# A change to a kernel

A Trainium2 kernel in Tile. Each change is traced through the code before it is run; then its result is given, and at the end why.

## The inputs

From the reference program:

~~~python
D_MODEL = 2048
BATCH = 1
SEQ = 512
DEPTH = 1
ATTN_HEADS = 8
QK_NOPE_DIM = 128
QK_ROPE_DIM = 64
QK_HEAD_DIM = QK_NOPE_DIM + QK_ROPE_DIM
V_HEAD_DIM = 128
Q_LORA_RANK = 512
KV_LORA_RANK = 512
ATTN_WIDTH = ATTN_HEADS * V_HEAD_DIM
ROPE_THETA = 10000.0
Q_BLOCK = 128
LRU_WIDTH = D_MODEL - ATTN_WIDTH
LRU_BLOCKS = 8
LRU_BLOCK_DIM = LRU_WIDTH // LRU_BLOCKS
LRU_C = 8.0
CONV_WIDTH = 4
CONV_LEFT = 2
N_DIRS = 2
D_FF = 4 * D_MODEL
LN_EPS = 1e-5
RMS_EPS = 1e-6
DEEPNORM_ALPHA = (2.0 * DEPTH) ** 0.25
DEEPNORM_BETA = (8.0 * DEPTH) ** -0.25
IN_WIDTH = Q_LORA_RANK + KV_LORA_RANK + QK_ROPE_DIM + 2 * LRU_WIDTH
SPLIT_POINTS = (
    Q_LORA_RANK,
    Q_LORA_RANK + KV_LORA_RANK,
    Q_LORA_RANK + KV_LORA_RANK + QK_ROPE_DIM,
    Q_LORA_RANK + KV_LORA_RANK + QK_ROPE_DIM + LRU_WIDTH,
)
kernel_name = 'bidir_hybrid_mla_rglru_deepnorm'
_first_inputs = setup_inputs
_narrow_inputs = setup_inputs
~~~

The reference program's inputs, by name, type and shape:

~~~text
x: float32 [1, 512, 2048]
positions: int32 [1, 512]
ln_in_g: float32 [2048]
ln_in_b: float32 [2048]
w_in: float32 [1, 2048, 3136]
q_norm_g: float32 [1, 512]
kv_norm_g: float32 [1, 512]
w_uq: float32 [1, 512, 1536]
w_ukv: float32 [1, 512, 2048]
conv_w: float32 [1, 4, 1024]
conv_b: float32 [1, 1024]
rg_w_a: float32 [1, 2, 8, 128, 128]
rg_b_a: float32 [1, 2, 8, 128]
rg_w_i: float32 [1, 2, 8, 128, 128]
rg_b_i: float32 [1, 2, 8, 128]
rg_lambda: float32 [1, 2, 1024]
w_out: float32 [1, 2048, 2048]
ln1_g: float32 [1, 2048]
ln1_b: float32 [1, 2048]
w_up: float32 [1, 2048, 8192]
w_down: float32 [1, 8192, 2048]
ln2_g: float32 [1, 2048]
ln2_b: float32 [1, 2048]
~~~

## The kernel

This version passes the check below.

~~~python
import math
import numpy as np
import concourse.bass as bass
import concourse.tile as tile
from concourse import mybir
from concourse.masks import make_identity
F32 = mybir.dt.float32
F32R = mybir.dt.float32r
I32 = mybir.dt.int32
AF = mybir.ActivationFunctionType
ALU = mybir.AluOpType
AX = mybir.AxisListType.X
PSUM = bass.MemoryType.PSUM
DRAM = bass.MemoryType.DRAM
P = 128
S = 512
D = 2048
KT = D // P
DFF = 8192
NH = 8
LRU = 1024
ALPHA = 2.0 ** 0.25
SCALE = 192.0 ** -0.5
LN_EPS = 1e-5
RMS_EPS = 1e-6
_VECS = [("ln_in_g", 16), ("ln_in_b", 16), ("q_norm_g", 4), ("kv_norm_g", 4), ("conv_w", 32),
         ("conv_b", 8), ("rg_b_a", 16), ("rg_b_i", 16), ("rg_lambda", 16), ("ln1_g", 16),
         ("ln1_b", 16), ("ln2_g", 16), ("ln2_b", 16)]
_COL = {}
_n = 0
for _name, _w in _VECS:
    _COL[_name] = _n
    _n += _w
NVEC = _n
NCONST = 4
PO1, PO2 = 100, 100
XL0, CKV0, KPE0, CQ0, GL0 = 0, 8, 12, 13, 17
def body(tc, x, pos, vecs, consts, w_in, w_uq, w_kn, w_v, w_rg, w_out, w_up, w_down, out):
    nc = tc.nc
    V, A, T, G = nc.vector, nc.scalar, nc.tensor, nc.gpsimd
    class pool:
        def __init__(self, name, side="left", bufs=1, space=None):
            kw = dict(space=space) if space is not None else dict(side=side)
            self.cm = tc.tile_pool(name=name, bufs=bufs, **kw)
            self.p = self.cm.__enter__()
            self.tile = self.p.tile
        def free(self):
            self.cm.__exit__(None, None, None)
    def free(p):
        p.free()
    dram = pool("dram", space=DRAM)
    ps = pool("ps", space=PSUM)
    cp = pool("const")
    wr = pool("wring")
    h_dram = dram.tile([KT, P, S], F32, name="h_dram")
    h1_dram = dram.tile([KT, P, S], F32, name="h1_dram")
    u_dram = [dram.tile([P, 8, 8, S // 2], F32, name=f"u_dram{c}") for c in range(4)]
    vec = cp.tile([P, NVEC], F32, name="vec")
    nc.sync.dma_start(out=vec, in_=vecs)
    con = cp.tile([P, NCONST], F32, name="con")
    nc.sync.dma_start(out=con, in_=consts)
    ident = cp.tile([P, P], F32, name="ident")
    make_identity(nc, ident)
    ones = cp.tile([P, P], F32, name="ones")
    V.memset(ones, 1.0)
    mhalf = cp.tile([P, 4], F32, name="mhalf")
    V.memset(mhalf, -0.5)
    def col(name, k):
        c = _COL[name] + k
        return vec[:, c:c + 1]
    def slab(src, w=1024, dst=None):
        with tc.high_priority(offset=PO1):
            return slab_(src, w, dst)
    def slab_(src, w, dst):
        raw = wr.tile([P, 1024], F32, tag="raw", name="raw", bufs=3)
        nc.sync.dma_start(out=raw[:, :w], in_=src)
        if dst is None:
            hi = wr.tile([P, 1024], F32R, tag="whi", name="whi", bufs=3)
            lo = wr.tile([P, 1024], F32R, tag="wlo", name="wlo", bufs=2)
        else:
            hi, lo = dst
        A.activation(hi[:, :w], raw[:, :w], AF.Copy)
        V.tensor_tensor(out=lo[:, :w], in0=raw[:, :w], in1=hi[:, :w].bitcast(F32), op=ALU.subtract)
        return hi, lo
    def mm3(acc, wh, wl, xh, xl, first, last):
        T.matmul(acc, wh, xh, start=first, stop=False)
        T.matmul(acc, wh, xl, start=False, stop=False)
        T.matmul(acc, wl, xh, start=False, stop=last)
    def linear(slabs, xh, xl, kts, loaded=None):
        acc = ps.tile([P, S], F32, tag="mm", name="mm", bufs=3)
        n = len(kts)
        per = 8
        for s0 in range(0, n, per):
            m = min(per, n - s0)
            wh, wl = loaded[s0 // per] if loaded else slab(slabs[kts[s0] // per], m * P)
            for j in range(m):
                kt = kts[s0 + j]
                mm3(acc, wh[:, j * P:(j + 1) * P], wl[:, j * P:(j + 1) * P], xh[kt], xl[kt],
                    s0 + j == 0, s0 + j == n - 1)
        return acc
    def split(f, hi, lo):
        A.activation(hi, f, AF.Copy)
        V.tensor_tensor(out=lo, in0=f, in1=hi.bitcast(F32), op=ALU.subtract)
    def stats_add(f, stats, j):
        tr = ps.tile([P, 4, P], F32, tag="tr", name="tr", bufs=3)
        for t in range(4):
            T.transpose(out=tr[:, t, :], in_=f[:, t * P:(t + 1) * P], identity=ident)
        for t in range(4):
            V.bn_stats(out=stats[:, t, j, :], in_=tr[:, t, :])
    def to_tokens(f, stats, j):
        tr = ps.tile([P, 4, P], F32, tag="tr", name="tr", bufs=3)
        for t in range(4):
            T.transpose(out=tr[:, t, :], in_=f[:, t * P:(t + 1) * P], identity=ident)
        for t in range(4):
            V.bn_stats(out=stats[:, t, j, :], in_=tr[:, t, :])
        A.activation(f, tr.rearrange("p a b -> p (a b)"), AF.Copy)
    def normalise(R, stats, sp, then):
        mv = aggr(stats, KT, sp)
        rs = rsqrt_cols(mv[:, :, 1], LN_EPS, sp)
        nb = sp.tile([P, 4], F32, name="nb")
        V.scalar_tensor_tensor(out=nb, in0=mv[:, :, 0], scalar=-1.0, in1=rs, op0=ALU.mult, op1=ALU.mult)
        for g in range(0, KT, 4):
            for t in range(4):
                v = R[:, g:g + 4, t, :]
                if t % 2 or g > 0:
                    V.tensor_scalar(out=v, in0=v, scalar1=mv[:, t, 0:1], scalar2=rs[:, t:t + 1],
                                    op0=ALU.subtract, op1=ALU.mult)
                else:
                    A.activation(v, v, AF.Identity, scale=rs[:, t:t + 1], bias=nb[:, t:t + 1])
            for k in range(g, g + 4):
                then(k)
    def affine(k, f, gname, bname):
        tf = to_features(f)
        if k % 2:
            A.activation(f, tf, AF.Identity, scale=col(gname, k), bias=col(bname, k))
        else:
            V.tensor_scalar(out=f, in0=tf, scalar1=col(gname, k), scalar2=col(bname, k),
                            op0=ALU.mult, op1=ALU.add)
    def to_features(f):
        tr = ps.tile([P, 4, P], F32, tag="tr", name="trb", bufs=3)
        for t in range(4):
            T.transpose(out=tr[:, t, :], in_=f[:, t * P:(t + 1) * P], identity=ident)
        return tr.rearrange("p a b -> p (a b)")
    def rsqrt_cols(var, eps, sp):
        ve = sp.tile([P, 4], F32, name="ve")
        V.tensor_scalar(out=ve, in0=var, scalar1=eps, scalar2=None, op0=ALU.add)
        rs = sp.tile([P, 4], F32, name="rs")
        G.tensor_tensor(out=rs, in0=ve, in1=mhalf, op=ALU.pow)
        return rs
    def bcast(c4, sp):
        bc = ps.tile([P, S], F32, tag="tr", name="bc", bufs=3)
        for t in range(4):
            dg = sp.tile([P, P], F32, tag="dg", name="dg", bufs=2)
            V.tensor_scalar(out=dg, in0=ident, scalar1=c4[:, t:t + 1], scalar2=None, op0=ALU.mult)
            T.matmul(bc[:, t * P:(t + 1) * P], ones, dg, start=True, stop=True)
        return bc
    def aggr(stats, n, sp):
        mv = sp.tile([P, 4, 2], F32, name="mv")
        for t in range(4):
            V.bn_aggr(out=mv[:, t, :], in_=stats[:, t, :n, :])
        return mv
    cn_p = pool("cn")
    lat = {n: cn_p.tile([P, 4, S], F32R, name=n) for n in ("cqh", "cql", "ckh", "ckl")}
    cqh, cql, ckh, ckl = ([lat[n][:, k] for k in range(4)] for n in ("cqh", "cql", "ckh", "ckl"))
    ctab = cn_p.tile([P, S], F32, name="ctab")
    stab = cn_p.tile([P, S], F32, name="stab")
    KA = cn_p.tile([P, S], F32R, name="KA")
    KB = cn_p.tile([P, S], F32R, name="KB")
    yl_p = pool("yl", "right")
    ylru = [yl_p.tile([P, S], F32, name=f"ylru{k}") for k in range(8)]
    h_p = pool("h", "right")
    hh = [h_p.tile([P, S], F32R, name=f"hh{k}") for k in range(KT)]
    hl = [h_p.tile([P, S], F32R, name=f"hl{k}") for k in range(KT)]
    ORDER = "x0 k0 k1 x1 k2 k3 x2 p0 q0 x3 q1 q2 x4 q3 g0 x5 g1 g2 x6 g3 x7 g4 g5 g6 g7".split()
    BASE = {"x": XL0, "k": CKV0, "p": KPE0, "q": CQ0, "g": GL0}
    order_n = [BASE[w[0]] + int(w[1]) for w in ORDER]
    HS = S // 2
    st_p = pool("start", "right")
    xt = [st_p.tile([P, D], F32, name=f"x{t}") for t in range(4)]
    def x_load(t):
        for c in range(2):
            nc.sync.dma_start(out=xt[t][:, c * 1024:(c + 1) * 1024],
                              in_=x[t * P:(t + 1) * P, c * 1024:(c + 1) * 1024])
    NG = 3
    spare = [tuple(lat[n][:, 2 * g:2 * g + 2].rearrange("p a b -> p (a b)") for n in nn)
             for nn in (("cqh", "cql"), ("ckh", "ckl")) for g in range(2)]
    sl = {}
    def g_slab(n, hf):
        m = order_n[n]
        sl[n, hf] = slab_(w_in[2 * m + hf], 1024, None if hf == 0 and n < 2 else spare.pop(0))
    x_load(0)
    x_load(1)
    for n in range(NG):
        g_slab(n, 0)
    x_load(2)
    for n in range(NG):
        g_slab(n, 1)
    x_load(3)
    for th in range(2):
        for t in (2 * th, 2 * th + 1):
            st = st_p.tile([P, 4, 6], F32, name="st", bufs=2)
            for c in range(4):
                V.bn_stats(out=st[:, c, :], in_=xt[t][:, c * S:(c + 1) * S])
            mv = st_p.tile([P, 2], F32, name="mvx", bufs=2)
            V.bn_aggr(out=mv, in_=st)
            ve = st_p.tile([P, 1], F32, name="vex", bufs=2)
            V.tensor_scalar(out=ve, in0=mv[:, 1:2], scalar1=LN_EPS, scalar2=None, op0=ALU.add)
            rs = st_p.tile([P, 1], F32, name="rsx", bufs=2)
            G.tensor_tensor(out=rs, in0=ve, in1=mhalf[:, 0:1], op=ALU.pow)
            for c in range(2):
                v = xt[t][:, c * 1024:(c + 1) * 1024]
                V.tensor_scalar(out=v, in0=v, scalar1=mv[:, 0:1], scalar2=rs,
                                op0=ALU.subtract, op1=ALU.mult)
        hs = slice(th * HS, (th + 1) * HS)
        for k in range(KT):
            tr = ps.tile([P, 2, P], F32, tag="tr", name="trx", bufs=3)
            for t in range(2):
                T.transpose(out=tr[:, t, :], in_=xt[2 * th + t][:, k * P:(k + 1) * P], identity=ident)
            hf = st_p.tile([P, HS], F32, name="hf", bufs=16)
            A.activation(hf, tr.rearrange("p a b -> p (a b)"), AF.Identity,
                         scale=col("ln_in_g", k), bias=col("ln_in_b", k))
            split(hf, hh[k][:, hs], hl[k][:, hs])
            nc.sync.dma_start(out=h_dram[k][:, hs], in_=hf)
    zpre = {}
    zacc = [ps.tile([P, S], F32, tag="mm", name="mm", bufs=3) for _ in range(NG)]
    for th in range(2):
        hs = slice(th * HS, (th + 1) * HS)
        for hf in range(2):
            for j in range(8):
                k = 8 * hf + j
                ws = slice(j * P, (j + 1) * P)
                for n in range(NG):
                    wh, wl = sl[n, hf]
                    o = zacc[n][:, hs]
                    T.matmul(o, wh[:, ws], hh[k][:, hs], start=th == 0 and k == 0, stop=False)
                    T.matmul(o, wh[:, ws], hl[k][:, hs], start=False, stop=False)
                    T.matmul(o, wl[:, ws], hh[k][:, hs], start=False, stop=th == 1 and k == KT - 1)
    for n in range(NG):
        zpre[order_n[n]] = zacc[n]
    free(st_p)
    wk = pool("work", "right")
    posi = wk.tile([P, S], I32, tag="gelu", name="posi", bufs=2)
    nc.sync.dma_start(out=posi, in_=pos)
    ang = wk.tile([P, S], F32, tag="a2", name="ang", bufs=2)
    V.tensor_copy(out=ang, in_=posi)
    V.tensor_scalar(out=ang, in0=ang, scalar1=con[:, 0:1], scalar2=None, op0=ALU.mult)
    nrd = wk.tile([P, S], F32, tag="hb", name="nrd", bufs=2)
    MAGIC = 12582912.0
    V.tensor_scalar(out=nrd, in0=ang, scalar1=1.0 / (2 * math.pi), scalar2=MAGIC,
                    op0=ALU.mult, op1=ALU.add)
    V.tensor_scalar(out=nrd, in0=nrd, scalar1=-MAGIC, scalar2=None, op0=ALU.add)
    c1, c2 = 6.25, 0.033203125
    c3 = 2 * math.pi - c1 - c2
    for c in (c1, c2, c3):
        V.scalar_tensor_tensor(out=ang, in0=nrd, scalar=-c, in1=ang, op0=ALU.mult, op1=ALU.add)
    V.tensor_scalar(out=ang, in0=ang, scalar1=3.1415925, scalar2=-3.1415925,
                    op0=ALU.min, op1=ALU.max)
    A.activation(nrd, ang, AF.Abs)
    A.activation(stab, ang, AF.Sin)
    A.activation(ctab, nrd, AF.Sin, scale=-1.0, bias=con[:, 2:3])
    V.tensor_scalar(out=stab, in0=stab, scalar1=con[:, 1:2], scalar2=None, op0=ALU.mult)
    def rotary(acc, o, wp):
        z = wp.tile([P, S], F32, tag="rz", name="rz")
        A.activation(z, acc, AF.Copy)
        zs = wp.tile([P, S], F32, tag="rzs", name="rzs")
        for q in range(4):
            nc.sync.dma_start(out=zs[q * 32:(q + 1) * 32], in_=z[(q ^ 1) * 32:(q ^ 1) * 32 + 32])
        V.tensor_tensor(out=z, in0=z, in1=ctab, op=ALU.mult)
        V.tensor_tensor(out=zs, in0=zs, in1=stab, op=ALU.mult)
        V.tensor_tensor(out=o, in0=z, in1=zs, op=ALU.add)
    lamv = vec[:, _COL["rg_lambda"]:_COL["rg_lambda"] + 16]
    sp_ = {n: cp.tile([P, 16], F32, name="sp_" + n) for n in "abcde"}
    V.tensor_scalar(out=sp_["a"], in0=lamv, scalar1=-1.0, scalar2=None, op0=ALU.mult)
    V.tensor_tensor(out=sp_["b"], in0=sp_["a"], in1=lamv, op=ALU.min)
    V.tensor_scalar(out=sp_["a"], in0=sp_["a"], scalar1=0.0, scalar2=None, op0=ALU.max)
    V.memset(sp_["c"], math.e)
    G.tensor_tensor(out=sp_["d"], in0=sp_["c"], in1=sp_["b"], op=ALU.pow)
    V.tensor_scalar(out=sp_["b"], in0=sp_["d"], scalar1=2.0, scalar2=None, op0=ALU.add)
    V.reciprocal(out=sp_["b"], in_=sp_["b"])
    V.tensor_tensor(out=sp_["b"], in0=sp_["d"], in1=sp_["b"], op=ALU.mult)
    V.tensor_tensor(out=sp_["c"], in0=sp_["b"], in1=sp_["b"], op=ALU.mult)
    V.memset(sp_["d"], 1.0 / 19)
    for m in (17, 15, 13, 11, 9, 7, 5, 3, 1):
        V.tensor_tensor(out=sp_["d"], in0=sp_["d"], in1=sp_["c"], op=ALU.mult)
        V.tensor_scalar(out=sp_["d"], in0=sp_["d"], scalar1=1.0 / m, scalar2=None, op0=ALU.add)
    V.tensor_tensor(out=sp_["d"], in0=sp_["d"], in1=sp_["b"], op=ALU.mult)
    V.scalar_tensor_tensor(out=sp_["a"], in0=sp_["d"], scalar=2.0, in1=sp_["a"],
                           op0=ALU.mult, op1=ALU.add)
    sp8 = cp.tile([P, 16], F32, name="sp8")
    V.tensor_scalar(out=sp8, in0=sp_["a"], scalar1=8.0, scalar2=None, op0=ALU.mult)
    sp8n = cp.tile([P, 16], F32, name="sp8n")
    V.tensor_scalar(out=sp8n, in0=sp_["a"], scalar1=-8.0, scalar2=None, op0=ALU.mult)
    zslabs = {}
    def z_load(n):
        zslabs[n] = [slab(w_in[2 * n]), slab(w_in[2 * n + 1])]
    def z_tile(n):
        if n in zpre:
            return zpre.pop(n)
        return linear([w_in[2 * n], w_in[2 * n + 1]], hh, hl, range(KT))
    xps = {}
    def lru_in(b):
        acc = z_tile(XL0 + b)
        xp = wk.tile([P, S + 4], F32, tag="xp", name="xp", bufs=2)
        V.memset(xp[:, 0:2], 0.0)
        V.memset(xp[:, S + 2:S + 4], 0.0)
        A.activation(xp[:, 2:S + 2], acc, AF.Copy)
        xps[b] = xp
    def lru_block(b):
        xp = xps.pop(b)
        xc = wk.tile([P, S], F32, tag="xc", name="xc", bufs=2)
        V.tensor_scalar(out=xc, in0=xp[:, 0:S], scalar1=col("conv_w", b), scalar2=None, op0=ALU.mult)
        for tap in range(1, 4):
            V.scalar_tensor_tensor(out=xc, in0=xp[:, tap:tap + S], scalar=col("conv_w", tap * 8 + b),
                                   in1=xc, op0=ALU.mult, op1=ALU.add)
        V.tensor_scalar(out=xc, in0=xc, scalar1=col("conv_b", b), scalar2=None, op0=ALU.add)
        xh = wk.tile([P, S], F32R, tag="xch", name="xch")
        xl = wk.tile([P, S], F32R, tag="xcl", name="xcl")
        split(xc, xh, xl)
        wh, wl = slab(w_rg[b], 512)
        r, i, a = {}, {}, {}
        for d in range(2):
            for g, (dst, bn) in enumerate(((r, "rg_b_a"), (i, "rg_b_i"))):
                gp = ps.tile([P, S], F32, tag="sc", name="gp", bufs=2)
                j = (2 * d + g) * P
                mm3(gp, wh[:, j:j + P], wl[:, j:j + P], xh, xl, True, True)
                dst[d] = wk.tile([P, S], F32, tag="ri"[g], name="ri", bufs=2)
                A.activation(dst[d], gp, AF.Sigmoid, bias=col(bn, d * 8 + b))
        th = {}
        for d in range(2):
            V.tensor_tensor(out=i[d], in0=i[d], in1=xc, op=ALU.mult)
            th[d] = wk.tile([P, S], F32, tag="th", name="th", bufs=2)
            A.activation(th[d], r[d], AF.Tanh, scale=sp8[:, d * 8 + b:d * 8 + b + 1])
        for d in range(2):
            a[d] = r[d]
            A.activation(a[d], r[d], AF.Exp, scale=sp8n[:, d * 8 + b:d * 8 + b + 1])
        hd = {}
        for d in range(2):
            a2 = wk.tile([P, S], F32, tag="a2", name="a2", bufs=2)
            A.activation(a2, a[d], AF.Square)
            V.scalar_tensor_tensor(out=th[d], in0=a2, scalar=1.0, in1=th[d], op0=ALU.add, op1=ALU.mult)
        for d in range(2):
            A.activation(th[d], th[d], AF.Sqrt)
            V.tensor_tensor(out=i[d], in0=i[d], in1=th[d], op=ALU.mult)
            hd[d] = ylru[b] if d == 0 else wk.tile([P, S], F32, tag="hb", name="hb", bufs=2)
            if d == 0:
                V.tensor_tensor_scan(out=hd[d], data0=a[d], data1=i[d], initial=0.0,
                                     op0=ALU.mult, op1=ALU.add)
            else:
                V.tensor_tensor_scan(out=hd[d][:, ::-1], data0=a[d][:, ::-1], data1=i[d][:, ::-1],
                                     initial=0.0, op0=ALU.mult, op1=ALU.add)
        V.tensor_tensor(out=ylru[b], in0=hd[0], in1=hd[1], op=ALU.add)
    craw = {}
    def latent_in(n0, k, who):
        if k == 0:
            craw[who] = [wk.tile([P, 4, 4, 6], F32, tag="cst", name="cst")]
        acc = z_tile(n0 + k)
        c = wk.tile([P, S], F32, tag=f"craw{k}", name="craw")
        A.activation(c, acc, AF.Copy)
        stats_add(c, craw[who][0], k)
        craw[who].append(c)
    def latent_norm(who, gname, ch, cl):
        st, raw = craw[who][0], craw[who][1:]
        mv = aggr(st, 4, wk)
        ms = wk.tile([P, 4], F32, tag="ms", name="msq")
        V.tensor_tensor(out=ms, in0=mv[:, :, 0], in1=mv[:, :, 0], op=ALU.mult)
        V.tensor_tensor(out=ms, in0=ms, in1=mv[:, :, 1], op=ALU.add)
        rs = rsqrt_cols(ms, RMS_EPS, wk)
        bc = bcast(rs, wk)
        for k in range(4):
            V.scalar_tensor_tensor(out=raw[k], in0=raw[k], scalar=col(gname, k), in1=bc,
                                   op0=ALU.mult, op1=ALU.mult)
            split(raw[k], ch[k], cl[k])
    def gate_in(b):
        acc = z_tile(GL0 + b)
        g = wk.tile([P, S], F32, tag="gelu", name="gelu", bufs=2)
        A.activation(g, acc, AF.Gelu_apprx_tanh)
        V.tensor_tensor(out=ylru[b], in0=g, in1=ylru[b], op=ALU.mult)
    pend = []
    for step, what in enumerate(ORDER):
        c, k = what[0], int(what[1])
        if c == "x":
            lru_in(k)
            pend.append((step + 2, k))
        elif c == "k":
            latent_in(CKV0, k, "k")
            if k == 3:
                latent_norm("k", "kv_norm_g", ckh, ckl)
        elif c == "q":
            latent_in(CQ0, k, "q")
            if k == 3:
                latent_norm("q", "q_norm_g", cqh, cql)
        elif c == "p":
            ko = wk.tile([P, S], F32, tag="ko", name="ko")
            rotary(z_tile(KPE0), ko, wk)
            split(ko, KA, KB)
        else:
            gate_in(k)
        while pend and pend[0][0] <= step:
            lru_block(pend.pop(0)[1])
    free(wk)
    free(h_p)
    ya_p = pool("ya", "right")
    yah = [ya_p.tile([P, S], F32R, name=f"yah{k}") for k in range(8)]
    yal = [ya_p.tile([P, S], F32R, name=f"yal{k}") for k in range(8)]
    at = pool("attn", "right")
    def v_pair(hp):
        vh = at.tile([P, 4, 256], F32R, tag="vh", name="vh", bufs=2)
        vl = at.tile([P, 4, 256], F32R, tag="vl", name="vl", bufs=2)
        wh, wl = slab(w_v[hp])
        for t in range(0, 4, 2):
            acc = ps.tile([P, S], F32, tag="mm", name="mmv", bufs=3)
            for u in range(2):
                sl = slice((t + u) * P, (t + u + 1) * P)
                o = acc[:, u * 256:(u + 1) * 256]
                for k in range(4):
                    ws = slice(k * 256, (k + 1) * 256)
                    T.matmul(o, ckh[k][:, sl], wh[:, ws], start=(k == 0 and u == 0), stop=False)
                    T.matmul(o, ckl[k][:, sl], wh[:, ws], start=False, stop=False)
                    T.matmul(o, ckh[k][:, sl], wl[:, ws], start=False, stop=(k == 3 and u == 1))
            split(acc, vh[:, t:t + 2, :].rearrange("p a b -> p (a b)"),
                  vl[:, t:t + 2, :].rearrange("p a b -> p (a b)"))
        return vh, vl
    vs, Qs, qk, pqs = {}, {}, {}, {}
    def q_pe(hp):
        acc = linear([w_uq[8 + hp]], cqh, cql, range(4))
        qo = at.tile([P, S], F32, tag="f", name="qo", bufs=2)
        rotary(acc, qo, at)
        for u in range(2):
            q = at.tile([P, S], F32R, tag="Q", name="Q", bufs=4)
            a0, b0 = u * 64, (1 - u) * 64
            A.activation(q[a0:a0 + 64], qo[a0:a0 + 64], AF.Copy)
            V.tensor_tensor(out=q[b0:b0 + 64], in0=qo[a0:a0 + 64],
                            in1=q[a0:a0 + 64].bitcast(F32), op=ALU.subtract)
            Qs[2 * hp + u] = q
    def proj(hd):
        ops = []
        for wsrc, xh, xl in ((w_uq[hd], cqh, cql), (w_kn[hd], ckh, ckl)):
            acc = linear([wsrc], xh, xl, range(4))
            hi = at.tile([P, S], F32R, tag="qkh", name="qkh", bufs=4)
            lo = at.tile([P, S], F32R, tag="qkl", name="qkl", bufs=4)
            A.activation(hi, acc, AF.Copy)
            V.tensor_tensor(out=lo, in0=acc, in1=hi.bitcast(F32), op=ALU.subtract)
            ops += [hi, lo]
        qk[hd] = ops
    def scores(hd):
        qh, ql, kh, kl = qk.pop(hd)
        Q = Qs.pop(hd)
        pq = []
        for t in range(4):
            sl = slice(t * P, (t + 1) * P)
            sc = ps.tile([P, S], F32, tag="sc", name="scr", bufs=2)
            T.matmul(sc, qh[:, sl], kh, start=True, stop=False)
            T.matmul(sc, qh[:, sl], kl, start=False, stop=False)
            T.matmul(sc, ql[:, sl], kh, start=False, stop=False)
            T.matmul(sc, Q[:, sl], KA, start=False, stop=False)
            T.matmul(sc, Q[:, sl], KB, start=False, stop=True)
            mx = at.tile([P, 1], F32, tag="mx", name="mx", bufs=4)
            V.reduce_max(out=mx, in_=sc, axis=AX)
            nm = at.tile([P, 1], F32, tag="nm", name="nm", bufs=4)
            V.tensor_scalar(out=nm, in0=mx, scalar1=-SCALE, scalar2=None, op0=ALU.mult)
            p = at.tile([P, S], F32, tag="p", name="p", bufs=8)
            sm = at.tile([P, 1], F32, tag="sm", name="sm", bufs=4)
            A.activation(p, sc, AF.Exp, bias=nm, scale=SCALE, accum_out=sm)
            rc = at.tile([P, 1], F32, tag="rc", name="rc", bufs=4)
            V.reciprocal(out=rc, in_=sm)
            V.tensor_scalar(out=p, in0=p, scalar1=rc, scalar2=None, op0=ALU.mult)
            pq.append(p)
        pqs[hd] = pq
    def weighted(hd):
        vh, vl = vs[hd // 2]
        vo = (hd % 2) * P
        pq = pqs.pop(hd)
        pth, ptl = [], []
        for kt in range(4):
            tr = ps.tile([P, S], F32, tag="tr", name="trp", bufs=3)
            for t in range(4):
                T.transpose(out=tr[:, t * P:(t + 1) * P], in_=pq[t][:, kt * P:(kt + 1) * P],
                            identity=ident)
            pth.append(at.tile([P, S], F32R, tag="pth", name="pth", bufs=5))
            ptl.append(at.tile([P, S], F32R, tag="ptl", name="ptl", bufs=5))
            split(tr, pth[kt], ptl[kt])
        acc = ps.tile([P, S], F32, tag="mm", name="mmo", bufs=3)
        for kt in range(4):
            mm3(acc, vh[:, kt, vo:vo + P], vl[:, kt, vo:vo + P], pth[kt], ptl[kt],
                kt == 0, kt == 3)
        split(acc, yah[hd], yal[hd])
    def prep(hd):
        if hd < NH:
            proj(hd)
            if hd % 2 == 0:
                q_pe(hd // 2)
                vs[hd // 2] = v_pair(hd // 2)
    prep(0)
    scores(0)
    prep(1)
    for hd in range(NH):
        if hd + 1 < NH:
            scores(hd + 1)
        weighted(hd)
        prep(hd + 2)
    free(at)
    free(cn_p)
    ta_p = pool("topsA")
    oph, opf, opl = {}, {}, {}
    def op_tiles(p, names):
        for n in names:
            oph[n] = p.tile([P, 8, HS], F32R, name=n + "h")
            opf[n] = p.tile([P, 8, HS], F32, name=n + "l")
            opl[n] = opf[n].bitcast(F32R)
    op_tiles(ta_p, ("T1", "T2"))
    r_p = pool("r")
    R = r_p.tile([P, KT, 4, P], F32, name="R")
    r = [R[:, k].rearrange("p a b -> p (a b)") for k in range(KT)]
    ly = pool("ly", "right")
    ylh, yll = [], []
    for b in range(8):
        hi = ly.tile([P, S], F32R, name=f"ylh{b}")
        lo = ly.tile([P, S], F32R, name=f"yll{b}")
        split(ylru[b], hi, lo)
        ylh.append(hi)
        yll.append(lo)
    yh, yl = yah + ylh, yal + yll
    order = list(range(8, 16)) + list(range(8))
    st1 = r_p.tile([P, 4, KT, 6], F32, name="st1")
    for n in range(KT):
        hres = ly.tile([P, S], F32, tag="hres", name="hres", bufs=3)
        nc.sync.dma_start(out=hres, in_=h_dram[n])
        acc = linear([w_out[2 * n], w_out[2 * n + 1]], yh, yl, order)
        V.scalar_tensor_tensor(out=r[n], in0=hres, scalar=ALPHA, in1=acc, op0=ALU.mult, op1=ALU.add)
        to_tokens(r[n], st1, n)
    free(ly)
    free(ya_p)
    free(yl_p)
    b_p = pool("bops", "right")
    op_tiles(b_p, ("B11", "X4", "B21", "B22", "T3"))
    BLK = {(0, 0): "B11", (0, 1): "X4", (1, 0): "B21", (1, 1): "B22"}
    o_p = pool("outs", "right")
    def h1_out(k):
        affine(k, r[k], "ln1_g", "ln1_b")
        for t in range(2):
            n = BLK[k // 8, t]
            split(r[k][:, t * HS:(t + 1) * HS], oph[n][:, k % 8], opl[n][:, k % 8])
        nc.sync.dma_start(out=h1_dram[k], in_=r[k])
    normalise(R, st1, r_p, h1_out)
    def mm_blocks(acc, wh, wl, hf, j):
        ws = slice(j * P, (j + 1) * P)
        for t in range(2):
            b = BLK[hf, t]
            o = acc[:, t * HS:(t + 1) * HS]
            first, last = hf == 0 and j == 0, hf == 1 and j == 7
            T.matmul(o, wh[:, ws], oph[b][:, j], start=first and t == 0, stop=False)
            T.matmul(o, wh[:, ws], opl[b][:, j], start=False, stop=False)
            T.matmul(o, wl[:, ws], oph[b][:, j], start=False, stop=last and t == 1)
    def classic(slabs, evac, between=()):
        between = list(between)
        for n in range(2):
            acc = ps.tile([P, S], F32, tag="mm", name="mm", bufs=3)
            for hf in range(2):
                wh, wl = slab(slabs[2 * n + hf])
                for j in range(8):
                    mm_blocks(acc, wh, wl, hf, j)
                if between:
                    between.pop(0)()
            evac(n, acc)
    def up_out(ch, o):
        V.tensor_tensor(out=o[:, 4:7:2, :], in0=o[:, 1:4:2, :], in1=o[:, 0:2, :], op=ALU.subtract)
        V.tensor_tensor(out=o[:, 5, :], in0=o[:, 3, :], in1=o[:, 4, :], op=ALU.subtract)
        V.tensor_tensor(out=o[:, 7, :], in0=o[:, 2, :], in1=o[:, 5, :], op=ALU.subtract)
        nc.sync.dma_start(out=u_dram[ch // 8][:, ch % 8], in_=o)
    def up_evac(o, n, acc):
        t = o[:, 2 * n:2 * n + 2, :].rearrange("p a b -> p (a b)")
        A.activation(t, acc, AF.Relu)
        A.activation(t, t, AF.Square)
    def o_tile():
        return o_p.tile([P, 8, HS], F32, tag="uo", name="uo", bufs=2)
    NCL = 2
    NG = 3
    os_ = [o_tile(), o_tile()]
    acc = [ps.tile([P, S], F32, tag="mm", name="mm", bufs=3) for _ in range(NG)]
    spare = [(oph[n][:, 4 * g:4 * g + 4, :].rearrange("p j s -> p (j s)"),
              opl[n][:, 4 * g:4 * g + 4, :].rearrange("p j s -> p (j s)"))
             for n in ("T1", "T2") for g in range(2)]
    sl = {}
    for hf in range(2):
        for n in range(NG):
            if hf == 0 and n < 2:
                sl[n, hf] = slab(w_up[2 * n + hf])
            else:
                sl[n, hf] = slab(w_up[2 * n + hf], dst=spare.pop(0))
    for hf in range(2):
        for j in range(8):
            for n in range(NG):
                mm_blocks(acc[n], *sl[n, hf], hf, j)
    for n in range(NG):
        up_evac(os_[n // 2], n % 2, acc[n])
        if n % 2 == 1:
            up_out(n // 2, os_[n // 2])
    for n in range(NG, 2 * NCL):
        if n % 2 == 0 and n > NG:
            os_.append(o_tile())
        acc = ps.tile([P, S], F32, tag="mm", name="mm", bufs=3)
        for hf in range(2):
            wh, wl = slab(w_up[2 * n + hf])
            for j in range(8):
                mm_blocks(acc, wh, wl, hf, j)
        up_evac(os_[n // 2], n % 2, acc)
        if n % 2 == 1:
            up_out(n // 2, os_[n // 2])
    hv = R.rearrange("p k a b -> p k (a b)")
    for g in range(0, 8, 4):
        b11, b12 = hv[:, g:g + 4, :HS], hv[:, g:g + 4, HS:]
        b21, b22 = hv[:, 8 + g:12 + g, :HS], hv[:, 8 + g:12 + g, HS:]
        for o, x, y, n in ((b11, b12, b11, "T1"), (b12, b22, b12, "T3"), (b22, b22, b11, "T2"),
                           (b21, b21, b22, "X4")):
            V.tensor_tensor(out=o, in0=x, in1=y, op=ALU.subtract)
            split(o, oph[n][:, g:g + 4, :], opl[n][:, g:g + 4, :])
    free(r_p)
    ws_p = pool("ws")
    lon = [0]
    def wsplit(f):
        with tc.high_priority(offset=PO2):
            return wsplit_(f)
    def wsplit_(f):
        hi = wr.tile([P, 1024], F32R, tag="whi", name="whi", bufs=3)
        lon[0] += 1
        if lon[0] % 3:
            lo = wr.tile([P, 1024], F32R, tag="wlo", name="wlo", bufs=2)
        else:
            lo = ws_p.tile([P, 1024], F32R, tag="wlo", name="wlo")
        split(f, hi, lo)
        return hi, lo
    def wraw(k):
        if k % 7 < 3:
            return wr.tile([P, 1024], F32, tag="raw", name="raw", bufs=3)
        return ws_p.tile([P, 1024], F32, tag="raw", name="raw", bufs=4)
    rawn = [0]
    def wload(src):
        t = wraw(rawn[0])
        rawn[0] += 1
        nc.sync.dma_start(out=t, in_=src)
        return t
    def product(acc, w, n, first):
        wh, wl = w
        sk = dict(skip_group_check=not first)
        for j in range(8):
            ws = slice(j * P, (j + 1) * P)
            T.matmul(acc, wh[:, ws], oph[n][:, j], start=first and j == 0, stop=False, **sk)
            T.matmul(acc, wh[:, ws], opl[n][:, j], start=False, stop=False, **sk)
            T.matmul(acc, wl[:, ws], oph[n][:, j], start=False, stop=j == 7, **sk)
    def tt(o, x, y, op):
        V.tensor_tensor(out=o, in0=x, in1=y, op=op)
    def winograd(slabs, evac, hook=lambda n: None):
        a11 = wload(slabs[0])
        a21 = wload(slabs[2])
        a22 = wload(slabs[3])
        a12 = wload(slabs[1])
        bank = lambda tag, bufs: ps.tile([P, HS], F32, tag=tag, name="st_" + tag, bufs=bufs)
        half = lambda n: ws_p.tile([P, HS], F32, tag=n, name=n, bufs=2)
        a, b, c, d = bank("mm", 3), bank("sc", 2), bank("tr", 3), bank("mm", 3)
        s1, s7 = half("s1"), half("s7")
        product(a, wsplit(a11), "B11", True)
        hook("B11")
        A.activation(s1, a, AF.Copy)
        tt(a11, a11, a21, ALU.subtract)
        product(b, wsplit(a11), "T3", True)
        A.activation(s7, b, AF.Copy)
        tt(a21, a21, a22, ALU.add)
        product(c, wsplit(a21), "T1", True)
        tt(s7, s7, c, ALU.add)
        product(b, wsplit(a22), "X4", False)
        hook("X4")
        tt(a11, a22, a11, ALU.subtract)
        product(a, wsplit(a12), "B21", False)
        hook("B21")
        evac("c11", a, None)
        tt(a12, a12, a11, ALU.subtract)
        product(c, wsplit(a12), "B22", False)
        hook("B22")
        product(d, wsplit(a11), "T2", True)
        tt(s1, s1, d, ALU.add)
        evac("c21", s1, b)
        evac("c12", s1, c)
        evac("c22", s1, s7)
    def u_load(c, name, op):
        q = ("B11", "B12", "B21", "B22", "T1", "T2", "T3", "T4").index(name)
        for g in range(2):
            js = slice(4 * g, 4 * g + 4)
            t = opf[op][:, js, :]
            nc.sync.dma_start(out=t, in_=u_dram[c][:, js, q, :])
            f = lambda x: x[:, js, :].rearrange("p j s -> p (j s)")
            split(t.rearrange("p j s -> p (j s)"), f(oph[op]), f(opl[op]))
    def next_ops(c):
        return lambda n: u_load(c, "B12" if n == "X4" else n, n)
    for ch in range(NCL, DFF // 256):
        o = o_tile()
        def evac(which, x, y):
            t = o[:, 2 * int(which[1]) + int(which[2]) - 3, :]
            if y is not None:
                tt(t, x, y, ALU.add)
                x = t
            A.activation(t, x, AF.Relu)
            A.activation(t, t, AF.Square)
        winograd([w_up[4 * ch + i] for i in range(4)], evac,
                 *([next_ops(0)] if ch == DFF // 256 - 1 else ()))
        up_out(ch, o)
    free(o_p)
    NCH = 4
    r_p = pool("r2")
    R = r_p.tile([P, KT, 4, P], F32, name="R2")
    r = [R[:, k].rearrange("p a b -> p (a b)") for k in range(KT)]
    rp = [R[:, 2 * i:2 * i + 2].rearrange("p n a b -> p (n a b)").rearrange("p (q s) -> p q s", q=4)
          for i in range(KT // 2)]
    st2 = r_p.tile([P, 4, KT, 6], F32, name="st2")
    def r_init(i):
        for k in (2 * i, 2 * i + 1):
            nc.sync.dma_start(out=r[k], in_=h1_dram[k])
            A.activation(r[k], r[k], AF.Copy, scale=ALPHA)
    NCL2 = 1
    for c in range(NCH):
        if c == 0:
            r_init(0)
        for i in range(KT // 2):
            sl = [w_down[(c * KT + 2 * i) * 2 + q] for q in range(4)]
            if i < NCL2:
                def evac(n, acc):
                    tt(r[2 * i + n], r[2 * i + n], acc, ALU.add)
                classic(sl, evac, [lambda n=n: u_load(c, n, n) for n in ("T3", "T1", "T2")] if i == 0 else ())
                if i == NCL2 - 1:
                    u_load(c, "T4", "X4")
            else:
                q = rp[i]
                def evac(which, x, y):
                    t = q[:, 2 * int(which[1]) + int(which[2]) - 3, :]
                    if which == "c11":
                        tt(t, t, x, ALU.add)
                    elif which == "c22":
                        tt(y, y, x, ALU.add)
                        tt(t, t, y, ALU.add)
                    else:
                        tt(t, t, y, ALU.add)
                        tt(t, t, x, ALU.add)
                def prev_stats(n, i=i):
                    if n == "B21" and i > 0:
                        for k in (2 * i - 2, 2 * i - 1):
                            to_tokens(r[k], st2, k)
                hook = () if c + 1 < NCH and i < KT // 2 - 1 else \
                    (next_ops(c + 1),) if c + 1 < NCH else (prev_stats,)
                winograd(sl, evac, *hook)
            if c == 0 and i + 1 < KT // 2:
                r_init(i + 1)
    for k in (KT - 2, KT - 1):
        to_tokens(r[k], st2, k)
    def h2_out(k):
        affine(k, r[k], "ln2_g", "ln2_b")
        nc.sync.dma_start(out=out[k], in_=r[k])
    normalise(R, st2, r_p, h2_out)
    free(r_p)
    free(ws_p)
    free(ta_p)
    free(b_p)
    free(wr)
    free(cp)
    free(ps)
    free(dram)
def _slabs(w):
    k, n = w.shape
    kt = k // P
    a = w.reshape(kt, P, n // P, P).transpose(2, 1, 0, 3)
    per = min(8, kt)
    a = a.reshape(n // P, P, kt // per, per * P).transpose(0, 2, 1, 3)
    return np.ascontiguousarray(a.reshape(-1, P, per * P))
def kernel(**inputs):
    import concourse.bacc as _bacc
    from concourse.bass_utils import run_bass_kernel_spmd as _run
    I = {k: np.asarray(v) for k, v in inputs.items()}
    cols = {}
    for name, w in _VECS:
        cols[name] = I[name].reshape(w, P).T
    vecs = np.ascontiguousarray(np.concatenate([cols[n] for n, _ in _VECS], axis=1))
    inv = (10000.0 ** (-np.arange(0, 64, 2) / 64.0)).astype(np.float32)
    consts = np.zeros((P, NCONST), np.float32)
    consts[:, 0] = np.tile(inv, 4)
    consts[:, 1] = np.where(np.arange(P) % 64 < 32, -1.0, 1.0)
    consts[:, 2] = np.float32(math.pi / 2)
    w = I["w_in"][0]
    cq, ckv, kpe, xl, gl = np.split(w, (512, 1024, 1088, 2112), axis=1)
    w_in = _slabs(np.concatenate([xl, ckv, kpe, kpe, cq, gl], axis=1))
    uq = I["w_uq"][0].reshape(512, NH, 192)
    w_uq = _slabs(np.concatenate([uq[:, :, :128].reshape(512, 1024),
                                  uq[:, :, 128:].reshape(512, 512)], axis=1))
    ukv = I["w_ukv"][0].reshape(512, NH, 256)
    w_kn = _slabs(ukv[:, :, :128].reshape(512, 1024))
    w_v = np.ascontiguousarray(ukv[:, :, 128:].reshape(4, P, 4, 256).transpose(2, 1, 0, 3)
                               .reshape(4, P, 1024))
    rg = np.stack([I["rg_w_a"][0], I["rg_w_i"][0]], axis=1)
    w_rg = np.ascontiguousarray(rg.transpose(2, 3, 0, 1, 4).reshape(8, P, 512))
    down = np.ascontiguousarray(I["w_down"][0].reshape(4, 8, 2, P, D).transpose(0, 2, 1, 3, 4)).reshape(4, D, D)
    arrays = {
        "x": np.ascontiguousarray(I["x"][0]),
        "pos": np.ascontiguousarray(np.broadcast_to(I["positions"][0][None], (P, S))),
        "vecs": vecs, "consts": consts, "w_in": w_in, "w_uq": w_uq, "w_kn": w_kn, "w_v": w_v,
        "w_rg": w_rg, "w_out": _slabs(I["w_out"][0]), "w_up": _slabs(I["w_up"][0]),
        "w_down": np.concatenate([_slabs(down[c]) for c in range(4)], axis=0),
    }
    nc = _bacc.Bacc("TRN2", target_bir_lowering=False, num_devices=1)
    args = [nc.dram_tensor(f"in_{k}", a.shape, mybir.dt.from_np(a.dtype), kind="ExternalInput").ap()
            for k, a in arrays.items()]
    args.append(nc.dram_tensor("out", (KT, P, S), F32, kind="ExternalOutput").ap())
    with tile.TileContext(nc) as tc:
        body(tc, *args)
    r = _run(nc, [{f"in_{k}": a for k, a in arrays.items()}], core_ids=[0])
    o = r.results[0]["out"].reshape(D, S)
    return np.ascontiguousarray(o.T).reshape(1, S, D)
~~~

## The check

Each version is built for the chip and then run in the instruction-level simulator with its race detector on. The run must end, and the outputs must be finite and agree with the reference within bounds. A version can fail by a data race, a semaphore race, a deadlock, NaN or inf, wrong values, a read of memory that it has not written, or a refusal by the build. The simulator fills memory that was never written with NaN and refuses most reads of bytes that still belong to an earlier tile. Tile gives a tile its slot at its first write; tiles of one tag take their slots in the order in which the code first writes them, while other ready work may be reordered; a deadlock over slots is found when the kernel is built. The race detector takes semaphore waits and drains, with what follows from them, as order. Queue order serves between TensorE's matmuls and transposes, except in the row-tile case below; on another engine it does not order a compute instruction's write after an earlier compute instruction's read, whatever the distance. It also counts as data races, when nothing orders them, two engines on one PSUM bank and 32-partition quadrant, reads included; two matmuls from different row tiles of one tiling mode into one bank and quadrant; and two Pool instructions in which different Q7 cores both read or both write the same 16 partitions, the cores being counted from each operand's start partition. A wait on an engine's compute instruction covers its earlier compute instructions. Most reads of SBUF or PSUM bytes last written under another tensor's name are refused, padding included.

## Change 1, to the kernel above

~~~diff
--- before.py
+++ after.py
@@ -107,28 +107,34 @@
             T.transpose(out=tr[:, t, :], in_=f[:, t * P:(t + 1) * P], identity=ident)
         for t in range(4):
             V.bn_stats(out=stats[:, t, j, :], in_=tr[:, t, :])
-    def to_tokens(f, stats, j):
-        tr = ps.tile([P, 4, P], F32, tag="tr", name="tr", bufs=3)
-        for t in range(4):
+    def to_tokens(f, stats, j, t0=0):
+        nt = f.shape[-1] // P
+        tr = ps.tile([P, nt, P], F32, tag="tr", name="tr", bufs=3)
+        for t in range(nt):
             T.transpose(out=tr[:, t, :], in_=f[:, t * P:(t + 1) * P], identity=ident)
-        for t in range(4):
-            V.bn_stats(out=stats[:, t, j, :], in_=tr[:, t, :])
+        for t in range(nt):
+            V.bn_stats(out=stats[:, t0 + t, j, :], in_=tr[:, t, :])
         A.activation(f, tr.rearrange("p a b -> p (a b)"), AF.Copy)
-    def normalise(R, stats, sp, then):
-        mv = aggr(stats, KT, sp)
-        rs = rsqrt_cols(mv[:, :, 1], LN_EPS, sp)
-        nb = sp.tile([P, 4], F32, name="nb")
+    def normalise(R, stats, sp, th, then):
+        mv = sp.tile([P, 2, 2], F32, name="mvh", bufs=2)
+        for u in range(2):
+            V.bn_aggr(out=mv[:, u, :], in_=stats[:, 2 * th + u, :KT, :])
+        ve = sp.tile([P, 2], F32, name="veh", bufs=2)
+        V.tensor_scalar(out=ve, in0=mv[:, :, 1], scalar1=LN_EPS, scalar2=None, op0=ALU.add)
+        rs = sp.tile([P, 2], F32, name="rsh", bufs=2)
+        G.tensor_tensor(out=rs, in0=ve, in1=mhalf[:, 0:2], op=ALU.pow)
+        nb = sp.tile([P, 2], F32, name="nbh", bufs=2)
         V.scalar_tensor_tensor(out=nb, in0=mv[:, :, 0], scalar=-1.0, in1=rs, op0=ALU.mult, op1=ALU.mult)
         for g in range(0, KT, 4):
-            for t in range(4):
-                v = R[:, g:g + 4, t, :]
-                if t % 2 or g > 0:
-                    V.tensor_scalar(out=v, in0=v, scalar1=mv[:, t, 0:1], scalar2=rs[:, t:t + 1],
+            for u in range(2):
+                v = R[:, g:g + 4, 2 * th + u, :]
+                if u or g > 0:
+                    V.tensor_scalar(out=v, in0=v, scalar1=mv[:, u, 0:1], scalar2=rs[:, u:u + 1],
                                     op0=ALU.subtract, op1=ALU.mult)
                 else:
-                    A.activation(v, v, AF.Identity, scale=rs[:, t:t + 1], bias=nb[:, t:t + 1])
+                    A.activation(v, v, AF.Identity, scale=rs[:, u:u + 1], bias=nb[:, u:u + 1])
             for k in range(g, g + 4):
-                then(k)
+                then(k, th)
     def affine(k, f, gname, bname):
         tf = to_features(f)
         if k % 2:
@@ -137,8 +143,9 @@
             V.tensor_scalar(out=f, in0=tf, scalar1=col(gname, k), scalar2=col(bname, k),
                             op0=ALU.mult, op1=ALU.add)
     def to_features(f):
-        tr = ps.tile([P, 4, P], F32, tag="tr", name="trb", bufs=3)
-        for t in range(4):
+        nt = f.shape[-1] // P
+        tr = ps.tile([P, nt, P], F32, tag="tr", name="trb", bufs=3)
+        for t in range(nt):
             T.transpose(out=tr[:, t, :], in_=f[:, t * P:(t + 1) * P], identity=ident)
         return tr.rearrange("p a b -> p (a b)")
     def rsqrt_cols(var, eps, sp):
@@ -507,7 +514,10 @@
             oph[n] = p.tile([P, 8, HS], F32R, name=n + "h")
             opf[n] = p.tile([P, 8, HS], F32, name=n + "l")
             opl[n] = opf[n].bitcast(F32R)
-    op_tiles(ta_p, ("T1", "T2"))
+    op_tiles(ta_p, ("B11", "B21", "T3"))
+    def parts(name):
+        return [(oph[name][:, 4 * g:4 * g + 4, :].rearrange("p j s -> p (j s)"),
+                 opl[name][:, 4 * g:4 * g + 4, :].rearrange("p j s -> p (j s)")) for g in range(2)]
     r_p = pool("r")
     R = r_p.tile([P, KT, 4, P], F32, name="R")
     r = [R[:, k].rearrange("p a b -> p (a b)") for k in range(KT)]
@@ -522,26 +532,47 @@
     yh, yl = yah + ylh, yal + yll
     order = list(range(8, 16)) + list(range(8))
     st1 = r_p.tile([P, 4, KT, 6], F32, name="st1")
-    for n in range(KT):
+    NL = 2
+    TH = [slice(0, HS), slice(HS, S)]
+    BLK = {(0, 0): "B11", (0, 1): "X4", (1, 0): "B21", (1, 1): "B22"}
+    def h1_out(k, th):
+        f = r[k][:, TH[th]]
+        affine(k, f, "ln1_g", "ln1_b")
+        n = BLK[k // 8, th]
+        split(f, oph[n][:, k % 8], opl[n][:, k % 8])
+        nc.sync.dma_start(out=h1_dram[k][:, TH[th]], in_=f)
+    for n in range(KT - NL):
         hres = ly.tile([P, S], F32, tag="hres", name="hres", bufs=3)
         nc.sync.dma_start(out=hres, in_=h_dram[n])
         acc = linear([w_out[2 * n], w_out[2 * n + 1]], yh, yl, order)
         V.scalar_tensor_tensor(out=r[n], in0=hres, scalar=ALPHA, in1=acc, op0=ALU.mult, op1=ALU.add)
         to_tokens(r[n], st1, n)
+    lw, lres = {}, {}
+    keep = parts("T3")
+    for n in range(KT - NL, KT):
+        for q in (1, 0):
+            lw[n, q] = slab(w_out[2 * n + q], dst=keep.pop(0) if n == KT - 1 else None)
+        lres[n] = ly.tile([P, S], F32, tag="hres", name="hres", bufs=3)
+        nc.sync.dma_start(out=lres[n], in_=h_dram[n])
+    for th in range(2):
+        if th == 1:
+            normalise(R, st1, r_p, 0, h1_out)
+        for n in range(KT - NL, KT):
+            acc = ps.tile([P, HS], F32, tag="mm", name="mmh", bufs=3)
+            for i, kt in enumerate(order):
+                wh, wl = lw[n, kt // 8]
+                ws = slice((kt % 8) * P, (kt % 8 + 1) * P)
+                mm3(acc, wh[:, ws], wl[:, ws], yh[kt][:, TH[th]], yl[kt][:, TH[th]], i == 0, i == KT - 1)
+            V.scalar_tensor_tensor(out=r[n][:, TH[th]], in0=lres[n][:, TH[th]], scalar=ALPHA, in1=acc,
+                                   op0=ALU.mult, op1=ALU.add)
+            to_tokens(r[n][:, TH[th]], st1, n, 2 * th)
     free(ly)
     free(ya_p)
     free(yl_p)
     b_p = pool("bops", "right")
-    op_tiles(b_p, ("B11", "X4", "B21", "B22", "T3"))
-    BLK = {(0, 0): "B11", (0, 1): "X4", (1, 0): "B21", (1, 1): "B22"}
+    op_tiles(b_p, ("X4", "B22", "T1", "T2"))
     o_p = pool("outs", "right")
-    def h1_out(k):
-        affine(k, r[k], "ln1_g", "ln1_b")
-        for t in range(2):
-            n = BLK[k // 8, t]
-            split(r[k][:, t * HS:(t + 1) * HS], oph[n][:, k % 8], opl[n][:, k % 8])
-        nc.sync.dma_start(out=h1_dram[k], in_=r[k])
-    normalise(R, st1, r_p, h1_out)
+    normalise(R, st1, r_p, 1, h1_out)
     def mm_blocks(acc, wh, wl, hf, j):
         ws = slice(j * P, (j + 1) * P)
         for t in range(2):
@@ -577,9 +608,7 @@
     NG = 3
     os_ = [o_tile(), o_tile()]
     acc = [ps.tile([P, S], F32, tag="mm", name="mm", bufs=3) for _ in range(NG)]
-    spare = [(oph[n][:, 4 * g:4 * g + 4, :].rearrange("p j s -> p (j s)"),
-              opl[n][:, 4 * g:4 * g + 4, :].rearrange("p j s -> p (j s)"))
-             for n in ("T1", "T2") for g in range(2)]
+    spare = [parts("T3")[0]] + parts("T1") + [parts("T3")[1]]
     sl = {}
     for hf in range(2):
         for n in range(NG):
@@ -587,10 +616,15 @@
                 sl[n, hf] = slab(w_up[2 * n + hf])
             else:
                 sl[n, hf] = slab(w_up[2 * n + hf], dst=spare.pop(0))
-    for hf in range(2):
-        for j in range(8):
+    for th in range(2):
+        for k in range(KT):
+            b, ws = BLK[k // 8, th], slice((k % 8) * P, (k % 8 + 1) * P)
             for n in range(NG):
-                mm_blocks(acc[n], *sl[n, hf], hf, j)
+                wh, wl = sl[n, k // 8]
+                o = acc[n][:, TH[th]]
+                T.matmul(o, wh[:, ws], oph[b][:, k % 8], start=th == 0 and k == 0, stop=False)
+                T.matmul(o, wh[:, ws], opl[b][:, k % 8], start=False, stop=False)
+                T.matmul(o, wl[:, ws], oph[b][:, k % 8], start=False, stop=th == 1 and k == KT - 1)
     for n in range(NG):
         up_evac(os_[n // 2], n % 2, acc[n])
         if n % 2 == 1:
@@ -715,13 +749,41 @@
         for k in (2 * i, 2 * i + 1):
             nc.sync.dma_start(out=r[k], in_=h1_dram[k])
             A.activation(r[k], r[k], AF.Copy, scale=ALPHA)
+    def last_pair(slabs):
+        keep = parts("T3") + parts("T1")
+        lw = [slab(x, dst=y) for x, y in zip(slabs, keep)]
+        for th in range(2):
+            if th == 1:
+                normalise(R, st2, r_p, 0, h2_out)
+            for n in range(2):
+                k = KT - 2 + n
+                acc = ps.tile([P, HS], F32, tag="mm", name="mmh", bufs=3)
+                for hf in range(2):
+                    wh, wl = lw[2 * n + hf]
+                    b = BLK[hf, th]
+                    for j in range(8):
+                        ws = slice(j * P, (j + 1) * P)
+                        mm3(acc, wh[:, ws], wl[:, ws], oph[b][:, j], opl[b][:, j],
+                            hf == 0 and j == 0, hf == 1 and j == 7)
+                f = r[k][:, TH[th]]
+                tt(f, f, acc, ALU.add)
+                to_tokens(f, st2, k, 2 * th)
+                if th == 0 and n == 0:
+                    for kk in (KT - 4, KT - 3):
+                        to_tokens(r[kk], st2, kk)
+    def h2_out(k, th):
+        f = r[k][:, TH[th]]
+        affine(k, f, "ln2_g", "ln2_b")
+        nc.sync.dma_start(out=out[k][:, TH[th]], in_=f)
     NCL2 = 1
     for c in range(NCH):
         if c == 0:
             r_init(0)
         for i in range(KT // 2):
             sl = [w_down[(c * KT + 2 * i) * 2 + q] for q in range(4)]
-            if i < NCL2:
+            if c == NCH - 1 and i == KT // 2 - 1:
+                last_pair(sl)
+            elif i < NCL2:
                 def evac(n, acc):
                     tt(r[2 * i + n], r[2 * i + n], acc, ALU.add)
                 classic(sl, evac, [lambda n=n: u_load(c, n, n) for n in ("T3", "T1", "T2")] if i == 0 else ())
@@ -740,7 +802,9 @@
                         tt(t, t, y, ALU.add)
                         tt(t, t, x, ALU.add)
                 def prev_stats(n, i=i):
-                    if n == "B21" and i > 0:
+                    if n == "X4" and i == KT // 2 - 2:
+                        u_load(c, "B12", "X4")
+                    if n == "B21":
                         for k in (2 * i - 2, 2 * i - 1):
                             to_tokens(r[k], st2, k)
                 hook = () if c + 1 < NCH and i < KT // 2 - 1 else \
@@ -748,12 +812,7 @@
                 winograd(sl, evac, *hook)
             if c == 0 and i + 1 < KT // 2:
                 r_init(i + 1)
-    for k in (KT - 2, KT - 1):
-        to_tokens(r[k], st2, k)
-    def h2_out(k):
-        affine(k, r[k], "ln2_g", "ln2_b")
-        nc.sync.dma_start(out=out[k], in_=r[k])
-    normalise(R, st2, r_p, h2_out)
+    normalise(R, st2, r_p, 1, h2_out)
     free(r_p)
     free(ws_p)
     free(ta_p)
~~~

### Trace

1. Hunks in order.
   - `to_tokens` takes its width from `f.shape[-1]` and a token offset `t0` (tag `tr`).
   - `normalise` handles one half `th` with two-column `mvh`, `veh`, `rsh`, `nbh`, `bufs=2`.
   - `to_features` takes its width from `f`.
   - `ta_p` holds B11, B21, T3 instead of T1, T2; `parts` is added.
   - The w_out loop runs n=0..13; n=14,15 run in halves from `lw`, with `normalise(...,0,...)` in between.
   - `b_p` holds X4, B22, T1, T2; `normalise(...,1,...)` follows.
   - `spare` becomes T3[0], T1[0], T1[1], T3[1].
   - The NG=3 up matmuls go half by half.
   - `last_pair` and a moved `h2_out` are added; c=3, i=7 goes to `last_pair`.
   - `prev_stats` gains an X4 load and loses `i > 0`; the tail shrinks to `normalise(...,1,h2_out)`.

2. Helpers. For full `r[n]`, `f.shape[-1]` is 512 and nt=4; for `r[n][:, TH[th]]` it is 256 and nt=2. `tr` is [P,2,128], 1 KiB inside one bank, and the tag reserves the maximum of one bank. `A.activation(f, tr...)` has 256 columns on both sides. The latent path uses `stats_add`, which is unchanged, and `aggr` and `rsqrt_cols` still exist for it. Shapes close.

3. `normalise`. `mv` is [P,2,2] and `bn_aggr` reads `stats[:, 2*th+u, :KT, :]`. `G.tensor_tensor` has `ve` [P,2] and `mhalf[:, 0:2]` [P,2], all SBUF, legal on Pool. At u=0, g=0 ScalarE uses `rs[:,0:1]` and `nb[:,0:1]`, computing x*rs - mean*rs. Other slices subtract the mean and multiply by rs. Only `R[:, g:g+4, 2*th+u, :]` is touched. Two calls per pool meet `bufs=2`, so no slot wait exists.

4. Is every statistic of half 0 written before `normalise(R, st1, r_p, 0, h1_out)`? Trips n=0..13 write t=0..3. At th=0, n=14 and 15 write t=0,1 through `to_tokens(..., st1, n, 2 * th)` with 2*th=0. The call is at the head of th=1, so all 16 j are present for t=0,1. At th=1, t0=2 writes t=2,3 before the second call. Every read of `R` in half 0 is of written, token-major data, and n=14,15 half 1 is not touched by the first call. Closed.

5. Does `h1_out` at th=0 write a tile whose pool is not open? `BLK[0,0]` is B11 and `BLK[1,0]` is B21; both are in `ta_p`. X4 and B22 are used only at th=1, after `op_tiles(b_p, ...)`. `f` is 256 columns, matching `oph[n][:, k%8]`. The name tables are complete at each call.

6. Weights for n=14,15. `lw[14,1]` and `lw[14,0]` take two `whi` and both `wlo` slots; `lw[15,1]` and `lw[15,0]` go to T3[0] and T3[1]. `order` begins with kt=8: `lw[n,1]`, columns 0..127, `yh[8]`. Middle trip i=8: kt=0, `lw[n,0]`, `yh[0]`. Last: kt=7, stop true. This equals the pairing in `linear`, which used `slabs[kts[s0] // per]`. `hres` needs two of three slots.

7. Can holding both `wlo` slots close a cycle? The next ring user is `slab(w_up[0])`, later in the code. It waits for the th=1 matmuls, which need `lw`, y operands and an `mm` slot; none needs a w_up slab. Each `mm` tile is drained by its `scalar_tensor_tensor` straight after. T1 as a destination waits for the release of `ly`, `ya` and `yl`; the last readers of `ly` and `ya` are those same th=1 matmuls and residual adds. Raw slots held by waiting w_up slabs do not block them, since all four w_out raws come first in tag order. No cycle.

8. Space in the w_out phase. Left: const 2304, wring 32768, `ta_p` 49152, R 32768, st1 1536, small tiles 256 = 118784. Right: `yl` 16384, `ya` 32768, `ly` 32768+6144 = 88064. Total 206848 against about 212992 (208 KiB).
   Final phase: 2304 + 32768 + 114688 for seven operand names + `ws` 24576 (wlo 4096, raw 16384, s1 and s7 4096) + 32768 + 1536 + 256 = 208896. That leaves about 3,900. The old total was 208768, so growth is 128 bytes. The SBUF page of the Trainium skill gives about 208 KiB usable, so it fits.

9. Up loop. th=0, k=0, n=0: start=True on columns 0..255 of `acc[0]`. By the PSUM page of the Trainium skill this clears the bits of the whole 2 KiB bank on all written quadrants. At th=1, k=0, start=False meets clear bits in columns 256..511 and overwrites. No later start touches that bank. The last matmul, th=1, k=15, has stop=True, and `up_evac` reads afterwards. `b` is B11 then B21 for th=0 and X4 then B22 for th=1; weights `sl[n, k // 8]` match. Sums are right.

10. `spare` use: sl[2,0]→T3[0], sl[0,1]→T1[0], sl[1,1]→T1[1], sl[2,1]→T3[1]. Four distinct parts, none of them an operand of this loop. T3 held w_out halves; the new write is ordered after the th=1 w_out reads by Tile's tracking of the same tile. Later the `hv` loop writes T1, T3, T2, X4 after these reads, from `R` fully in feature form after both halves. n=3 uses `mm_blocks` with ring slabs. Clean.

11. DRAM halves: `h1_dram[k][:, TH[th]]` is written at th=0 and th=1 for every k, and `r_init` reads both halves under the same tile. Nothing is left unwritten.

12. Does `last_pair` find the right operands? For c=3, i=6, `product(b, wsplit(a22), "X4", False)` is T4's last use; then the hook runs `u_load(c, "B12", "X4")` with q=1 and c=3. B11, B21 and B22 of chunk 3 came from `next_ops(3)` at c=2, i=7. T3 and T1 are last read at i=6, and the four slabs go to T3[0], T3[1], T1[0], T1[1] in later program order. `lw[2*n+hf]` with `BLK[hf, th]` is C[n,th] = sum over hf, the same mapping as `classic`. `acc` is one accumulation of 48 matmuls, first at hf=0, j=0 and last at hf=1, j=7. Correct.

13. Statistics for `st2`. i=1 covers k=0,1; i=3 covers 4,5; i=6 covers 10,11 by the B21 hook. `last_pair` covers 12,13 at th=0, n=0 in full width, and 14,15 by halves. Can `i > 0` matter? Winograd starts at i=1 since `NCL2 = 1`. Pair 6 is finished by the `evac` calls at the end of i=6, before `last_pair`. No k is transposed twice: the old tail for 14,15 is removed.

14. `normalise(R, st2, r_p, 0, h2_out)` runs at th=1 after all half 0 statistics; `h2_out` is defined before the c loop. `tt(f, f, acc, ...)` at th=1 touches half 1 only, while the half 0 DMA reads half 0. The last `normalise` writes the other half of each `out[k]`, so `out` is complete.

15. Slots and engines in `last_pair`: the accumulators rotate in `mm`; `tr` order is th=0 tokens, then features, then th=1 tokens, each drained by its own readers. ScalarE and VectorE reads of one bank are serialised by Tile's bank tracking. Raw slots in `wr` come in code order after i=6's three there. No cycle and no conflict appears.

16. Weighing: no step yields a fault. The riskiest new access is the read of X4 as B12 in `last_pair`, closed by `if n == "X4" and i == KT // 2 - 2: u_load(c, "B12", "X4")`. Next is the early half 0 normalise, closed by the statistics count in step 4. The remaining risk is the margin of about 3,900 bytes. The forecast is a pass.

Verdict before the run: it passes the check (chance of passing: 88 in 100).

### Result

The version passed the check. It also gave the right result on a Trainium2 chip.

## Why change 1 passed

A near version read memory that it had not written, or went out of bounds:

~~~text
RuntimeError: Attempt to read data for sbuf tensor st2_13751 (id: 1596) accessed memory that's potentially conflicting with
  - uo_13488 (line 606, 
~~~

From that version to this one:

~~~diff
--- before.py
+++ after.py
@@ -769,4 +769,7 @@
                 tt(f, f, acc, ALU.add)
                 to_tokens(f, st2, k, 2 * th)
+                if th == 0 and n == 0:
+                    for kk in (KT - 4, KT - 3):
+                        to_tokens(r[kk], st2, kk)
     def h2_out(k, th):
         f = r[k][:, TH[th]]
~~~

The easiest place to break is the coverage of `st2`. In `normalise`, `V.bn_aggr(out=mv[:, u, :], in_=stats[:, 2 * th + u, :KT, :])` reads all 16 feature entries of a token block. `prev_stats` fills entries 2i-2 and 2i-1 at trips i=1 to 6, so 0 to 11. In the kernel before the change, trip i=7 of chunk 3 was also a Winograd product and its "B21" hook filled 12 and 13. Now that trip runs `last_pair`, which has no hook and itself fills 14 and 15.

The gap is closed inside `last_pair` by `for kk in (KT - 4, KT - 3): to_tokens(r[kk], st2, kk)`. It runs in full width at th=0, n=0, ahead of `normalise(R, st2, r_p, 0, h2_out)`.

The near version differs only by lacking those lines. Its entries 12 and 13 were never written, and the refused read of `st2` met bytes last held by `uo`, the tile of the freed `outs` pool. The reading instruction is likely the first `bn_aggr` over half 0; the message as printed does not name it. The deciding rule, that most reads of bytes last written under another tile's name are refused, comes from the check and the message. The coverage comes from the code.

The trace in hindsight. The forecast was right. Step 13 decided it: entries 0 to 11 from `prev_stats`, "`last_pair` covers 12,13 at th=0, n=0 in full width, and 14,15 by halves", with step 14 placing `normalise` after them. The recounts hold: 206848 and 208896 bytes, a margin of about 3,900 bytes, 48 matmuls per accumulation in `last_pair`. Step 16 ranked the X4 load as B12 the riskiest access, while the near run broke on the `st2` coverage. The pass settles the doubts on slots in steps 7 and 15 and on space in step 8. No step rested on a left-out line.

To carry over. When the last trip of a loop is replaced by a special routine, list what its hook did for the previous trip, and check by index that every entry a later aggregate reads is still written before it.
